# A change to a kernel

A Trainium2 kernel in raw Bass. Each change is traced through the code before it is run; then its result is given, and at the end why.

## The inputs

From the reference program:

~~~python
D_MODEL = 1024
BATCH = 1
SEQ = 1024
DEPTH = 1
D_MIX = 2 * D_MODEL
D_SSM = D_MIX // 2
SSM_HEAD_DIM = 64
SSM_HEADS = D_SSM // SSM_HEAD_DIM
SSM_GROUPS = 2
SSM_HEADS_PER_GROUP = SSM_HEADS // SSM_GROUPS
D_STATE = 128
D_CONV = 5
CHUNK = 128
D_XBC = D_SSM + 2 * SSM_GROUPS * D_STATE
D_ATTN = D_MIX - D_SSM
ATTN_HEADS = 8
ATTN_HEAD_DIM = D_ATTN // ATTN_HEADS // 2
ATTN_V_DIM = 2 * ATTN_HEAD_DIM
Q_BLOCK = 128
D_IN_PROJ = D_SSM + D_XBC + 2 * SSM_HEADS + 4 * D_ATTN
ALPHA = (2.0 * DEPTH) ** 0.25
BETA = (8.0 * DEPTH) ** -0.25
LN_EPS = 1e-5
RMS_EPS = 1e-5
_first_inputs = first_inputs
_narrow_inputs = first_inputs
CHUNK_2 = 64
D_MIX_2 = D_MODEL
HEAD_DIM = 64
GROUP_W = D_MIX_2 // 4
A_GROUPS = GROUP_W // HEAD_DIM
A_BLOCK = 128
B_HEADS = GROUP_W // HEAD_DIM
B_PREV_CHUNKS = 8
B_BAND = (B_PREV_CHUNKS + 1) * CHUNK_2
REL_CLIP = 128
C_HEADS = GROUP_W // HEAD_DIM
IDX_HEADS = 8
IDX_DIM = 64
TOPK_MAX = 256
T5_BUCKETS = 32
T5_MAX_DIST = 128
N_MEM = 256
def setup_inputs(seed=0):
    out = dict(first_inputs(seed))
    for name, value in second_inputs(seed + 1).items():
        if name != "x":
            out[name + "_2"] = value
    for name, value in third_inputs(seed + 2).items():
        if name != "x":
            out[name + "_3"] = value
    return out
def setup_inputs(seed=0):
    import zlib
    import numpy as np
    out = dict(_drawn_inputs(seed))
    spreads = {}
    factors = {'sinks_3': 2.82, 'norm_mlp_g_3': 2.714}
    for name, (base, spread) in spreads.items():
        noise = np.random.default_rng([zlib.crc32(name.encode()), seed]).standard_normal(out[name].shape)
        drawn = base * np.exp(spread * noise) if base else spread * noise
        out[name] = __import__('jax').numpy.asarray(drawn.astype(out[name].dtype))
    for name, factor in factors.items():
        out[name] = (out[name] * factor).astype(out[name].dtype)
    return out
~~~

## The kernel

This version passes the check below. Parts that the changes do not touch are left out, as marked.

~~~python
import math
from contextlib import ExitStack
import concourse.bass as bass
from concourse import mybir
P = 128
D = 1024
S = 1024
ST = S // P
KT = D // P
F32 = mybir.dt.float32
F32R = mybir.dt.float32r
ALU = mybir.AluOpType
# ... lines 13 to 16 left out
HD = 64
# ... lines 18 to 84 left out
class Transfers:
    def __init__(self, S, name, lanes, order=()):
        self.sems, self.values, self.n = [S[f"{name}{i}"] for i in range(lanes)], [0] * lanes, 0
        self.order = list(order)
        self.at = {x: (self.sems[i % lanes], 16 * (i // lanes + 1)) for i, x in enumerate(self.order)}
# ... lines 90 to 135 left out
    for half in range(2):
# ... lines 137 to 179 left out
    sp, S, L, dr, m = K.sp, K.S, K.loads, K.dr, K.p1
# ... lines 181 to 207 left out
def split_hi(K, item):
    a, S, m = K.a, K.S, K.p1
    a.wait_ge(*K.loads[("nat", item)])
    if item >= 4:
        a.wait_ge(S["nat_mm"], ST * (item // 2 - 1))
    a.activation(m.whi[item % 4], m.stage[item % 2], ACT.Copy).then_inc(S["nw_hi"], 1)
def split_lo(K, item):
    v, S, m = K.v, K.S, K.p1
    v.wait_ge(S["nw_hi"], item + 1)
    v.tensor_tensor(m.wlo[item % 4], m.stage[item % 2], m.whi[item % 4], ALU.subtract).then_inc(S["nw_lo"], 1)
def dve_norm(K):
    v, S, m = K.v, K.S, K.p1
# ... lines 220 to 225 left out
    def turned_lo(st):
        v.wait_ge(S["ln_hi"], st + 1)
        cols = slice(st * P, (st + 1) * P)
        v.tensor_tensor(K.hTlo[:, :, cols], by_k(K.pair[3]), K.hThi[:, :, cols], ALU.subtract).then_inc(S["ln_lo"], 1)
# ... lines 230 to 264 left out
    a, S, m = K.a, K.S, K.p1
# ... lines 266 to 288 left out
    pe, S, m = K.pe, K.S, K.p1
# ... lines 290 to 315 left out
def pool_norm(K):
    g, S, m = K.g, K.S, K.p1
    g.wait_ge(S["half"], 1)
    def saved(n):
        w, half = NAT[n // ST]
# ... lines 321 to 324 left out
    for st in range(ST):
        g.wait_ge(S["ln_var"], st + 1)
        s = K.stat[st][:, 14:15]
        g.tensor_tensor(s, s, K.half, ALU.pow).then_inc(S["ln_rstd"], 1)
# ... lines 329 to 343 left out
    for name, _, _ in ROW_KINDS:
# ... lines 345 to 354 left out
def act_item(K, n):
    if n >= len(ITEM0):
        return
    K.a.wait_ge(*K.loads[("item", n)])
# ... lines 359 to 363 left out
def dve_item(K, n):
# ... lines 365 to 367 left out
    K.v.tensor_tensor(K.it_lo[n % 2], K.it_stage[n % 2], K.it_hi[n % 2], ALU.subtract).then_inc(K.S["it_lo"], 1)
def item_quarter(K, n, pair, q):
    half, ks = q // 2, range(4 * (q % 2), 4 * (q % 2) + 4)
    ss = slice(half * 512, (half + 1) * 512)
# ... lines 372 to 379 left out
    sp, S, L, dr, m = K.sp, K.S, K.loads, K.dr, K.p2
# ... lines 381 to 397 left out
def pe_conv(K):
    pe, S, m = K.pe, K.S, K.p2
    def item(n):
# ... lines 401 to 442 left out
def act_conv(K):
    a, S, m = K.a, K.S, K.p2
# ... lines 445 to 453 left out
    for r in range(14):
# ... lines 455 to 467 left out
        if 0 <= silu < 12:
# ... lines 469 to 473 left out
            a.activation(to, m.acc[silu % 3], ACT.Silu, bias=K.convb[:, tile:tile + 1]).then_inc(S["conv_silu"], 1)
# ... lines 475 to 482 left out
        if r == 2:
# ... lines 484 to 486 left out
            a.activation(u, u, ACT.Exp, scale=-1.0).then_inc(S["dt_u"], 1)
# ... lines 488 to 495 left out
def dve_conv(K):
    v, S, vs, m = K.v, K.S, K.vs, K.p2
# ... lines 498 to 531 left out
    for r in range(12):
        tile = CONV_TILES[r]
        if r == 8:
# ... lines 535 to 537 left out
            v.tensor_tensor(K.to_end, K.bank[7][:, 0:256].rearrange("p (s n) -> p s n", s=ST), K.cum, ALU.subtract).then_inc(S["cum_sub"], 1)
# ... lines 539 to 568 left out
    g, S, m = K.g, K.S, K.p2
# ... lines 570 to 597 left out
    pe, S = K.pe, K.S
# ... lines 599 to 609 left out
def act_quarters(K, ks):
    a, S, qk = K.a, K.S, K.p3.qk
    for k in ks:
        x = k // 2
        if k % 2:
# ... lines 615 to 617 left out
            a.activation(qk[x % 3][0], K.bank[x % 2], ACT.Copy, scale=HD ** -0.5 if k // 4 % 2 == 0 else 1.0).then_inc(S["qk_hi"], 1)
        if k % 4 == 3:
            act_item(K, QK_ITEM + k // 4 + 2)
def dve_quarters(K, ks):
    v, S = K.v, K.S
    for k in ks:
        x = k // 2
        if k % 2:
# ... lines 626 to 628 left out
            hi, lo = K.p3.qk[x % 3]
            if k // 4 % 2 == 0:
                v.scalar_tensor_tensor(lo, K.bank[x % 2], HD ** -0.5, hi, ALU.mult, ALU.subtract).then_inc(S["qk_lo"], 1)
            else:
                v.tensor_tensor(lo, K.bank[x % 2], hi, ALU.subtract).then_inc(S["qk_lo"], 1)
# ... lines 634 to 636 left out
    sp, S, L, m = K.sp, K.S, K.loads, K.p3
# ... lines 638 to 661 left out
        for part in range(2):
# ... lines 663 to 684 left out
def pe_turned(K, c):
    pe, S, m = K.pe, K.S, K.p3
    pe.wait_ge(S["sc_misc"], K.misc_order.index(("turn", c)))
# ... lines 688 to 691 left out
def pe_scan(K):
    pe, S, m = K.pe, K.S, K.p3
# ... lines 694 to 707 left out
    def gathered(use, ch, scaled):
# ... lines 709 to 712 left out
        pe.wait_ge(S["sc_scaled"], scaled)
# ... lines 714 to 731 left out
        for half in range(2):
# ... lines 733 to 779 left out
    a, S, m = K.a, K.S, K.p3
# ... lines 781 to 784 left out
        for part, (table, mask) in enumerate(((K.dtA_hi, K.upper), (K.dtA_lo, K.upper), (K.dtA_hi, K.lower))):
# ... lines 786 to 834 left out
def pool_scan(K):
    g, S, m = K.g, K.S, K.p3
# ... lines 837 to 839 left out
    def scaled(r):
# ... lines 841 to 846 left out
        g.tensor_tensor(by_head(m.scaled), by_head(m.xs[r % 2]), per_head(K.dt_end, ch, d), ALU.mult).then_inc(S["sc_scaled"], 1)
    def weights(c, gr):
# ... lines 849 to 851 left out
        else:
            g.wait_ge(S["sc_misc"], K.misc_order.index(("cb", c)) + 1)
# ... lines 854 to 873 left out
    for c in range(ST + 1):
        if c < ST - 1:
            scaled(ST + c)
        if c:
            s = K.stat[c - 1][:, 2:4]
            g.wait_ge(S["sc_ms"], c)
            g.tensor_tensor(s, s, K.half.to_broadcast([P, 2]), ALU.pow).then_inc(S["sc_rms"], 1)
# ... lines 881 to 884 left out
        for done in range(c - 1, c) if 0 < c < ST - 1 else range(ST - 2, ST) if c == ST else ():
            g.wait_ge(S["sc_misc"], K.misc_order.index(("turn", done)) + 1)
            K.stores.start(g, ("y", done), K.yT_dram[0:KT, :, done * P:(done + 1) * P].rearrange("k p s -> p k s"), m.outT if done < ST - 1 else m.E)
def lambda_dots(K):
    v, S, lq = K.v, K.S, K.p4.lq
# ... lines 890 to 899 left out
def dve_scan(K):
    v, S, vs, m = K.v, K.S, K.vs, K.p3
# ... lines 902 to 910 left out
    def faded(use, ch, d):
        v.wait_ge(S["sc_m"], K.misc_order.index(use) + 1)
# ... lines 913 to 938 left out
        half = slice(gr * 512, (gr + 1) * 512)
# ... lines 940 to 957 left out
    v.tensor_tensor(K.dtA_lo, K.dtA, K.dtA_hi, ALU.subtract).then_inc(S["dtA_lo"], 1)
    for b in range(ST):
        ch = ST - 1 - b
        dve_quarters(K, QK_PLAN[b][0])
        if b:
# ... lines 963 to 966 left out
            v.wait_ge(S["sc_misc"], K.misc_order.index(("boff", b)) + 1)
# ... lines 968 to 981 left out
    for c in range(ST + 1):
# ... lines 983 to 988 left out
        if 0 < c < ST:
# ... lines 990 to 992 left out
            else:
                v.wait_ge(S["sc_m"], K.misc_order.index(("turn", c - 2)) + 1)
            v.tensor_tensor(by_head(m.y[c % 2]), by_head(K.pair[3]), per_head(K.from_start, c, 0), ALU.mult).then_inc(S["sc_misc"], 1)
        if c < ST:
# ... lines 997 to 999 left out
            if c:
                v.wait_ge(S["sc_misc"], K.misc_order.index(("off", c)) + 1)
# ... lines 1002 to 1017 left out
    S = K.S
# ... lines 1019 to 1022 left out
    for part in range(2):
# ... lines 1024 to 1026 left out
    sp, S, L, dr, m = K.sp, K.S, K.loads, K.dr, K.p4
# ... lines 1028 to 1045 left out
        for part in range(2):
# ... lines 1047 to 1049 left out
    for half in range(2):
# ... lines 1051 to 1061 left out
    pe, S, m = K.pe, K.S, K.p4
# ... lines 1063 to 1109 left out
def act_att(K):
    a, S, m = K.a, K.S, K.p4
    for r in range(UNITS + 5):
# ... lines 1113 to 1127 left out
        if r < UNITS:
            s = K.stat[r % 12]
            for i, mp in enumerate((m.map0[r % 3], m.map1[r % 2])):
                a.wait_ge(S["att_shift"], 2 * r + i + 1)
                a.activation(mp, mp, ACT.Exp, bias=s[:, i:i + 1], scale=-1.0, accum_out=s[:, 2 + i:3 + i]).then_inc(S["att_exp"], 1)
# ... lines 1133 to 1139 left out
    v, S, vs, m = K.v, K.S, K.vs, K.p4
# ... lines 1141 to 1187 left out
def pool_att(K):
    g, S, m = K.g, K.S, K.p4
    for u in range(UNITS + 1):
        if u < UNITS:
            s = K.stat[u % 12][:, 8:9]
            g.wait_ge(S["att_ms"], u + 1)
            g.tensor_tensor(s, s, K.half, ALU.pow).then_inc(S["att_root"], 1)
# ... lines 1195 to 1202 left out
    S = K.S
    e.wait_ge(S["att_y"], UNITS)
    e.wait_ge(S["att_yc"], UNITS)
    for half in range(14, 16):
# ... lines 1207 to 1209 left out
    sp, S, L, m = K.sp, K.S, K.loads, K.p5
# ... lines 1211 to 1222 left out
    a, S, m = K.a, K.S, K.p5
# ... lines 1224 to 1243 left out
def dve_group(K, g):
    v, S, m = K.v, K.S, K.p5
# ... lines 1246 to 1258 left out
    v.tensor_tensor(m.ylo[g % 2], m.ystage[g % 2], m.yhi[g % 2], ALU.subtract).then_inc(S["og_lo"], 1)
def sp_out1(K):
    sp, S, L, m = K.sp, K.S, K.loads, K.p5
# ... lines 1262 to 1279 left out
    pe, S, m = K.pe, K.S, K.p5
# ... lines 1281 to 1299 left out
    for n, kind in TAIL1:
# ... lines 1301 to 1317 left out
def act_out1(K):
    a, S, m = K.a, K.S, K.p5
# ... lines 1320 to 1324 left out
    for n, kind in TAIL1:
        if kind == "half":
            if n == 0:
                a.wait_ge(*K.loads["bcol"])
# ... lines 1329 to 1339 left out
def pool_out1(K):
    g, S, m = K.g, K.S, K.p5
    att_over(K, g)
    for st in range(ST):
        for i in range(2):
            g.wait_ge(S[("pj_var", "pj_var2")[i]], st + 1)
            s = K.stat[(2 * st + i) % 12][:, 14:15]
            g.tensor_tensor(s, s, K.half, ALU.pow).then_inc(S[("pj_std", "pj_std2")[i]], 1)
        g.wait_ge(S["pj_h2"], st + 1)
        K.stores.start(g, ("b1p", st), K.b2in_dram[st * P:(st + 1) * P, :], m.h2[st % 4])
def dve_out1(K):
    v, S, vs, m = K.v, K.S, K.vs, K.p5
# ... lines 1352 to 1393 left out
    v.wait_ge(*K.loads["bcol"])
    vs.mark(v.tensor_scalar(K.bcol8, K.bcol, HD ** -0.5, None, ALU.mult))
    v.wait_ge(vs.sem, vs.n)
    def low(st):
        cols = slice(st * P, (st + 1) * P)
        v.wait_ge(S["pj_hT"], st + 1)
        v.tensor_tensor(K.h2lo[:, :, cols], by_k(turn_pair(K, st)), K.h2hi[:, :, cols], ALU.subtract).then_inc(S["pj_hlo"], 1)
# ... lines 1401 to 1430 left out
EARLY_K = 6
# ... lines 1432 to 1436 left out
def act_part_y(K, q, out):
    a, S, o = K.a, K.S, K.project["b2p"]
    src, hi, _ = part_y(K, q, out)
# ... lines 1440 to 1448 left out
    a.activation(hi, src, ACT.Copy).then_inc(S["py_hi"], 1)
def dve_part_y(K, q, out):
    v, S = K.v, K.S
    src, hi, lo = part_y(K, q, out)
    v.wait_ge(*S.at("py_hi", 2 * q + out + 1))
    v.tensor_tensor(lo, src, hi, ALU.subtract).then_inc(S["py_lo"], 1)
def act_part_w(K, c):
    a, S, o = K.a, K.S, K.project["b2p"]
    ks = slice(K_ORDER[2 * c], K_ORDER[2 * c] + 2)
    for half in range(2):
# ... lines 1459 to 1461 left out
def dve_part_w(K, c):
    v, S, o = K.v, K.S, K.project["b2p"]
    ks = slice(K_ORDER[2 * c], K_ORDER[2 * c] + 2)
    for half in range(2):
        v.wait_ge(*S.at("pw_hi", 2 * c + half + 1))
        v.tensor_tensor(o.wlo[half][:, ks], o.w[half][:, ks], o.whi[half][:, ks], ALU.subtract).then_inc(S["pw_lo"], 1)
# ... lines 1468 to 1476 left out
    sp, S, L, o = K.sp, K.S, K.loads, K.project[p]
# ... lines 1478 to 1489 left out
def pe_project(K, p):
    pe, S, o = K.pe, K.S, K.project[p]
    for r in range(ST + 2):
# ... lines 1493 to 1500 left out
        if r < ST:
# ... lines 1502 to 1506 left out
            for c in range(KT // 2):
# ... lines 1508 to 1511 left out
                for half in range(2):
                    for j in (2 * c, 2 * c + 1):
                        hi = o.yhi[q % 2][:, j, cols]
                        lo = o.out_lo[:, j - EARLY_K, r * P:(r + 1) * P] if out else o.ylo[q][:, j, cols]
# ... lines 1516 to 1519 left out
def dve_project(K, p):
    v, S, vs, o = K.v, K.S, K.vs, K.project[p]
# ... lines 1522 to 1524 left out
    for r in range(ST + 1):
# ... lines 1526 to 1554 left out
        if r < ST:
# ... lines 1556 to 1562 left out
            if o.bias is not None:
                if r == 0:
                    v.wait_ge(*K.loads[(p, "bias")])
# ... lines 1566 to 1568 left out
    a, S, o = K.a, K.S, K.project[p]
# ... lines 1570 to 1588 left out
    g, S, o = K.g, K.S, K.project[p]
# ... lines 1590 to 1609 left out
    sp, S, L, dr, m = K.sp, K.S, K.loads, K.dr, K.p1
# ... lines 1611 to 1616 left out
    pe, S = K.pe, K.S
# ... lines 1618 to 1625 left out
def act_rows(K, i):
    a, S = K.a, K.S
    name, n, x, w, _ = row_pieces(K)[i]
# ... lines 1629 to 1631 left out
    sp, S, L = K.sp, K.S, K.loads
# ... lines 1633 to 1635 left out
    for name, _, _ in ROW_KINDS:
# ... lines 1637 to 1641 left out
    sp, S, L, m = K.sp, K.S, K.loads, K.p2
# ... lines 1643 to 1645 left out
    pe, S, m = K.pe, K.S, K.p2
# ... lines 1647 to 1661 left out
    a, S, m = K.a, K.S, K.p2
# ... lines 1663 to 1668 left out
def dve_memory(K):
    v, S, m = K.v, K.S, K.p2
    v.wait_ge(S["mem_hi"], 1)
    v.tensor_tensor(m.mk[1], K.bank[6], m.mk[0], ALU.subtract).then_inc(S["mem_lo"], 1)
def sp_memory_out(K):
    sp, S, L, m = K.sp, K.S, K.loads, K.p2
    sp.wait_ge(S["mem_lo"], 1)
    sp.wait_ge(S["mem_out"], 3)
    for part in range(2):
# ... lines 1678 to 1680 left out
    for part in range(2):
        e.wait_ge(*K.loads[("mk_out", part)])
    e.wait_ge(*K.loads["mv_out"])
ITEMS2 = [("ik", 0)] + [("iq", i) for i in range(4)] + [(k, i) for k in ("v", "u", "z", "bg", "mg", "dg", "bq", "bk", "bv", "mq", "dq", "dk", "dv") for i in range(2)]
COLS2 = {"u": 0, "v": 256, "z": 512, "bq": 768, "bk": 1024, "bv": 1280, "bg": 1536, "dq": 1792, "dk": 2048, "dv": 2304, "dg": 2560,
         "iq": 2816, "ik": 3328, "mq": 3400, "mg": 3656}
FIRST2 = 5
PARTED = ("ik", "iq", "bq", "bk", "mq", "dq", "dk")
# ... lines 1689 to 1696 stand in the diff
    return HD + IDX_HEADS if ITEMS2[n][0] == "ik" else P
def plan_two():
    quarters = [("q", x, part) for x in range(2 * FIRST2, len(HALVES2)) for part in range(2)]
    scores = [("s", n) for n in range(len(IDX_UNITS))]
    plan = [("iw",)]
    turns = {ITEM_AT[(k, i)]: (k, i) for k in ("v", "bv", "dv") for i in range(2)}
    due = []
    for c, q in enumerate(quarters):
# ... lines 1705 to 1712 left out
        n, half = HALVES2[q[1]]
        if q[2] and half and n in turns:
            due.append((c + 1, ("t",) + turns[n]))
        if q[2] and half and ITEMS2[n] == ("bg", 0):
            due += [(c, ("mix", 0)), (c + 2, ("mix", 1))]
    return plan + [event for _, event in due]
PLAN2 = plan_two()
MISC2 = [e for e in PLAN2 if e[0] in ("iw", "t", "mix")]
def stage_uses():
    return [(n, part) for n, (kind, _) in enumerate(ITEMS2) for part in range(1 if kind in "vuz" else 2 if kind in PARTED or kind in ("bv", "dv") else 1)]
USES2 = stage_uses()
RING2, SPARE2 = 6, 4
FIRST_USES = sum(n < FIRST2 for n, _ in USES2)
# ... lines 1726 to 1729 left out
def stage_free(K, e, n, part):
    j = USES2.index((n, part))
    if j < FIRST_USES:
        return
    m, was = USES2[j - (FIRST_USES if j < FIRST_USES + RING2 else RING2)]
    kind, i = ITEMS2[m]
    if kind in ("ik", "iq"):
        for to in range(2):
            e.wait_ge(*K.stores[("stack", m, was, to)])
    elif kind in ("u", "z"):
        e.wait_ge(K.S["sg_used"], 2 * i + (1 if kind == "u" else 2))
    elif kind == "v" or (kind in ("bv", "dv") and was == 0):
        e.wait_ge(K.S["p1_turned"], MISC2.index(("t", kind, i)) + 1)
    else:
        e.wait_ge(*K.stores[("pass", m, was)])
def row2(K, n, part, exact):
    return (K.t2.ring_r if exact else K.t2.ring)[stage_at(n, part)]
def weights2(K, n):
    m = K.t2
    return (m.hi_x[n - 2], m.lo_x[n - 2]) if 2 <= n < FIRST2 else (m.hi[n % 2], m.lo[n % 2])
def items_done(K, e, n):
    e.wait_ge(K.S["p1_mm"], HALF_AT[(n, 1)] + 1)
def sp_item2(K, n):
    if n >= len(ITEMS2):
        return
    kind, i = ITEMS2[n]
    m = rows_of(n)
    if n:
        K.sp.wait_ge(K.S["w2_lo"], n)
    K.loads.start(K.sp, ("item2", n), K.t2.stage[:, :, 0:m], columns(K.w2, COLS2[kind] + i * P, m))
def act_item2(K, n):
    a, m = K.a, rows_of(n)
    if n >= len(ITEMS2):
        return
# ... lines 1764 to 1772 stand in the diff
    if n >= len(ITEMS2):
# ... lines 1774 to 1791 stand in the diff
    n, half = HALVES2[x]
    if x in (FIRST2, FIRST2 + 1):
        return {FIRST2: 6, FIRST2 + 1: 5}[x]
    return n + 2 if n >= FIRST2 and half else None
def next_items():
    at, out = 0, {}
    for x in range(len(HALVES2)):
        n = following_item(x)
        if x == FIRST2 + 1:
            out[x] = [5, 6]
        elif x != FIRST2 and n is not None and n < len(ITEMS2):
            out[x] = [n]
    return out
SPLIT_AFTER = next_items()
def pe_half_quarter(K, x, part):
    pe, S, m = K.pe, K.S, K.t2
    n, half = HALVES2[x]
    hi, lo = weights2(K, n)
    w = rows_of(n)
    ss = slice(half * 512, (half + 1) * 512)
    if part == 0:
        if x < FIRST2 or (n >= FIRST2 and half == 0):
# ... lines 1814 to 1821 stand in the diff
            last = pe.matmul(K.bank[x % 2][0:w], a[:, k, 0:w], b[:, k, ss], start=part == 0 and i == 0, stop=part == 1 and i == 11)
            i += 1
    if part:
        last.then_inc(S["p1_mm"], 1)
GELU, SILU = ACT.Gelu_apprx_tanh, ACT.Silu
def act_half(K, x):
    a, S = K.a, K.S
    n, half = HALVES2[x]
    kind, i = ITEMS2[n]
    w, bank = rows_of(n), K.bank[x % 2]
# ... lines 1832 to 1860 stand in the diff
    sp, S, L, dr, m = K.sp, K.S, K.loads, K.dr, K.t2
    project_one_over(K, sp)
    L.start(sp, "sgu_g", m.g, rows(dr["a_ln_g_2"][0]))
    L.start(sp, "sgu_b", m.b, rows(dr["a_ln_b_2"][0]))
    L.start(sp, "sgu_ws", m.wsT, dr["a_ws_2_turned"])
    for kk in range(2):
        for r in range(2):
            L.start(sp, ("sgu_bs", kk, r), m.bs[r * HD:(r + 1) * HD, kk], rows(dr["a_bs_2"][0][2 * kk + r], HD))
    for n in range(FIRST2, len(ITEMS2)):
# ... lines 1870 to 1874 left out
        if n == ITEM_AT[("mq", 0)]:
            attention_queries(K, K.m_band, (2, 3))
        if n == ITEM_AT[("mq", 1)]:
# ... lines 1878 to 1880 left out
        if ITEMS2[n][0] in ("dq", "dk"):
            attention_keys(K, K.m_band, [n - ITEM_AT[("dq", 0)]])
def pe_two(K):
    pe, S, m = K.pe, K.S, K.t2
    pe.wait_ge(S["pj_hT"], ST)
    pe.wait_ge(S["pj_hlo"], ST)
    for x in range(FIRST2, 2 * FIRST2):
        for part in range(2):
            pe_half_quarter(K, x, part)
    for event in PLAN2:
# ... lines 1891 to 1907 left out
        else:
# ... lines 1909 to 1911 left out
            if event[0] == "iw":
                pe.wait_ge(S["p1_act"], HALF_AT[(0, 1)] + 1)
                for st in range(ST):
                    last = pe.transpose(K.bank[6][:, st * IDX_HEADS:(st + 1) * IDX_HEADS], m.iwT[HD:HD + IDX_HEADS, st * P:(st + 1) * P], K.eye[HD:HD + IDX_HEADS, HD:HD + IDX_HEADS])
            elif event[0] == "t":
                n = ITEM_AT[event[1:]]
                pe.wait_ge(S["p1_act"], HALF_AT[(n, 1)] + 1)
# ... lines 1919 to 1928 left out
def act_two(K):
    a, S, m = K.a, K.S, K.t2
    for x in range(FIRST2, 2 * FIRST2):
        act_half(K, x)
    for event in PLAN2:
# ... lines 1934 to 1942 left out
        elif event[0] in ("iw", "t"):
            a.wait_ge(S["p1_turned"], misc2(K, event) + 1)
            if event[0] == "iw":
                a.activation(K.iw.rearrange("p s h -> p (s h)"), K.bank[6][:, 0:ST * IDX_HEADS], ACT.Copy, scale=(IDX_HEADS * HD) ** -0.5).then_inc(S["p1_read"], 1)
# ... lines 1947 to 1949 left out
            else:
                n = ITEM_AT[event[1:]]
                stage_free(K, a, n, 1)
                a.activation(row2(K, n, 1, False), K.pair[3], ACT.Copy).then_inc(S["p1_read"], 1)
def sgu_norm(K):
    v, S, vs, m = K.v, K.S, K.vs, K.t2
# ... lines 1956 to 1963 left out
    v.tensor_scalar(m.rstd, m.stats[:, :, 7], LN_EPS, None, ALU.add).then_inc(S["sgu_var"], 1)
    for name in ("sgu_g", "sgu_b"):
        v.wait_ge(*K.loads[name])
    v.wait_ge(S["sgu_std"], 1)
    for st in range(ST):
        vs.mark(v.scalar_tensor_tensor(m.vn[:, st], m.vn[:, st], m.stats[:, st, 6:7], m.g, ALU.subtract, ALU.mult))
        v.wait_ge(vs.sem, vs.n)
        v.scalar_tensor_tensor(m.vn[:, st], m.vn[:, st], m.rstd[:, st:st + 1], m.b, ALU.mult, ALU.add).then_inc(S["sgu_vn"], 1)
        if st % 2:
            yield
class TopK:
    def __init__(self, K):
        self.K, self.steps = K, self.run()
        self.cost = [2 * (t + 1) * P / 960 + 0.2 for t in range(2, ST) for _ in range(TOPK // 8 + 1)]
        self.credit = 0.0
    def run(self):
        K = self.K
        v, S, vs = K.v, K.S, K.vs
        for t, view in K.sel.items():
            v.wait_ge(S["sel"], t - 1)
            for i in range(TOPK // 8):
                top = K.tops[i % 2]
                vs.mark(v.max(top, view))
                v.wait_ge(vs.sem, vs.n)
                vs.mark(v.match_replace(view, top, view, TAKEN))
# ... lines 1989 to 1997 left out
    def pump(self, us, scored):
        self.credit += us
        while self.cost and self.credit >= self.cost[0] and ST - 1 - (len(self.cost) - 1) // (TOPK // 8 + 1) <= scored:
            self.credit -= self.cost[0]
            self.step()
        self.credit = min(self.credit, 4.0)
def dve_two(K, top):
    v, S, vs, m = K.v, K.S, K.vs, K.t2
    for x in range(FIRST2, 2 * FIRST2):
        dve_half(K, x)
    norm, scored = iter(()), 0
    for event in PLAN2:
# ... lines 2010 to 2022 stand in the diff
            width = (t + 1) * P
            r, wcol, sel = m.relu[n % 3][:, 0:width], K.iw[:, t, h:h + 1], K.sel[t]
            if n == 0:
                v.wait_ge(S["p1_read"], misc2(K, ("iw",)) + 1)
            v.wait_ge(S["ix_relu"], n + 1)
            top.credit -= 0.4
# ... lines 2029 to 2033 left out
            if h == IDX_HEADS - 1:
                v.wait_ge(S["ix_add"], n + 1)
                v.memset(sel[0:HD, width - HD:width], MASKED).then_inc(S["sel"], 1)
                scored = t
        elif event[0] == "mix":
            kk = event[1]
            for _ in norm:
# ... lines 2041 to 2047 left out
            for kind in ("u", "z"):
                n = ITEM_AT[(kind, kk)]
                v.wait_ge(S["p1_act"], HALF_AT[(n, 1)] + 1)
                v.tensor_tensor(y, y, row2(K, n, 0, False), ALU.mult).then_inc(S["sg_used"], 1)
                v.wait_ge(S["sg_used"], 2 * kk + (1 if kind == "u" else 2))
def pool_two_first(K):
    g, S, m = K.g, K.S, K.t2
    project_one_over(K, g)
# ... lines 2056 to 2062 stand in the diff
                    out, rr = m.ik[part][to * HD:(to + 1) * HD], slice(0, HD)
                else:
                    out, rr = m.iq[2 * ITEMS2[n][1] + to][part * HD:(part + 1) * HD], slice(to * HD, (to + 1) * HD)
                K.stores.start(g, ("stack", n, part, to), out.bitcast(F32), src[rr].bitcast(F32))
        for item in SPLIT_AFTER.get(x, ()):
            pool_item2(K, item)
def pool_two(K):
    g, S, m = K.g, K.S, K.t2
    pool_two_first(K)
    for event in PLAN2:
        if event[0] == "q" and event[2]:
# ... lines 2074 to 2093 stand in the diff
            K.stores.start(g, ("pass", n, 1), K.pass_dram[event[1]][:, :, event[2] * P:(event[2] + 1) * P].rearrange("s p e -> p s e"), row2(K, n, 1, False).rearrange("p (s e) -> p s e", e=P))
        elif event[0] == "mix":
            kk = event[1]
            g.wait_ge(S["sg_used"], 2 * kk + 2)
            K.stores.start(g, ("b2y", kk), K.yT2_dram[kk], m.mixed[kk])
def store_order_two():
    order = [("stack", n, part, to) for n in range(FIRST2) for part in range(2) for to in range(2)]
    for event in PLAN2:
        if event[0] == "q" and event[2]:
            n, half = HALVES2[event[1]]
            kind, _ = ITEMS2[n]
# ... lines 2105 to 2114 left out
        for part in ([1] if kind in ("bv", "dv") else range(PASSED[kind])):
# ... lines 2116 to 2118 left out
def attention_queries(K, A, heads=range(4)):
    sp, L = K.sp, K.loads
    pass_stored(K, sp, A.kind + "q")
    for h in heads:
        rr = slice(h % 2 * HD, (h % 2 + 1) * HD)
        for part in range(2):
            L.start(sp, (A.kind, "q", h, part), A.q[h][part * HD:(part + 1) * HD].bitcast(F32), K.pass_dram[A.kind + "q"][h // 2, part][rr])
def attention_keys(K, A, heads=range(4)):
# ... lines 2127 to 2133 left out
        for part in range(2):
# ... lines 2135 to 2153 left out
def sp_attend(K):
    sp, S, L = K.sp, K.S, K.loads
    sp.wait_ge(S["p1_mm"], len(HALVES2))
# ... lines 2157 to 2167 left out
    for half in range(2):
        L.start(sp, ("b2p", "w", half), o.w[half], o.w_dram[:, half * 512:(half + 1) * 512].rearrange("(k p) n -> p k n", p=P))
    for q in range(2):
        sp_quarter(K, q)
def stage_of(K, u):
    return (K.m_band, K.m_mem, K.m_dsa)[u // A_UNITS], u % A_UNITS % 4, u % A_UNITS // 4
# ... lines 2174 to 2180 stand in the diff
        if u < ALL_UNITS:
            A, h, t = stage_of(K, u)
            bank, before = C.score_banks[u]
            width = C.widths[u]
            if t == 0:
                for part in range(2):
# ... lines 2187 to 2205 left out
        if u >= 0:
# ... lines 2207 to 2214 left out
            products(pe, out, [(val, C.turned[u % 3][:, i]) for i, val in enumerate(A.vals(h, t))]).then_inc(S["at_av"], 1)
def act_attend(K):
    a, S, C = K.a, K.S, K.attend
    for r in range(ALL_UNITS + 3):
        u = r - 1
        if 0 <= u < ALL_UNITS:
            e, s = C.maps[u % 4][:, 0:C.widths[u]], K.stat[u % 12]
            a.wait_ge(S["at_one"], u + 1)
            a.activation(e, e, ACT.Copy, scale=s[:, 2:3]).then_inc(S["at_scaled"], 1)
        u = r
        if u < ALL_UNITS:
            a.wait_ge(S["at_shift"], u + 1)
            e, s = C.maps[u % 4][:, 0:C.widths[u]], K.stat[u % 12]
            a.activation(e, e, ACT.Exp, bias=s[:, 0:1], scale=-1.0, accum_out=s[:, 1:2]).then_inc(S["at_exp"], 1)
# ... lines 2229 to 2237 left out
def dve_attend(K, top):
    v, S, vs, C = K.v, K.S, K.vs, K.attend
    def row_free(i):
        n, part = USES2[-RING2:][i]
        if ITEMS2[n][0] in ("bv", "dv") and part == 0:
            v.wait_ge(S["p1_turned"], misc2(K, ("t",) + ITEMS2[n]) + 1)
        else:
            v.wait_ge(*K.stores[("pass", n, part)])
    for r in range(ALL_UNITS + 6):
        u = r
        if u < ALL_UNITS:
            A, h, t = stage_of(K, u)
# ... lines 2250 to 2256 stand in the diff
            width = C.widths[u]
            e, s = C.maps[u % 4][:, 0:width], K.stat[u % 12]
            bias, bank = A.bias(h, t), bank_span(K, C.score_banks[u][0], width)
            if t == 0 and bias is not None:
                v.wait_ge(*K.loads[(A.kind, "table", h)])
                tab, x = A.table[:, h], (BAND if A.kind == "b" else S_LEN)
# ... lines 2263 to 2267 left out
            if A.sel and t in K.sel:
                n = 4 * (t - 2) + h
                v.wait_ge(S["at_mask"], n + 1)
                bias = C.mask[n % 2][:, 0:width]
# ... lines 2272 to 2276 left out
            if bias is None:
                v.tensor_scalar(e, bank, -1.0, 3e38, ALU.mult, ALU.min, accum_out=s[:, 0:1]).then_inc(S["at_shift"], 1)
            else:
                v.tensor_tensor_reduce(e, bank, bias, -1.0, 3e38, ALU.add, ALU.min, s[:, 0:1]).then_inc(S["at_shift"], 1)
# ... lines 2281 to 2294 left out
def pool_attend(K):
    g, S, C = K.g, K.S, K.attend
    def mask(n):
        if not 0 <= n < 4 * len(K.sel):
            return
        A, t, h = K.m_dsa, 2 + n // 4, n % 4
# ... lines 2301 to 2308 left out
        g.tensor_tensor(C.mask[n % 2][:, 0:(t + 1) * P], A.bias(h, t), K.sel[t], ALU.add).then_inc(S["at_mask"], 1)
    g.wait_ge(S["half"], 2)
    for u in range(ALL_UNITS):
        if u < ALL_UNITS:
            s = K.stat[u % 12]
            g.wait_ge(S["at_exp"], u + 1)
            g.tensor_tensor(s[:, 2:3], s[:, 1:2], K.minus, ALU.pow).then_inc(S["at_one"], 1)
        mask(u + 2 - K.m_dsa.u0 - 8)
        if u in (A_UNITS + 4, 2 * A_UNITS + 4):
            A = stage_of(K, u - 5)[0]
# ... lines 2319 to 2326 left out
    at, before, out = 0, {}, []
    for i, n in enumerate(sizes):
        at += at % n
        bank = lo + at % (hi - lo)
        at += n
        prior = [before[b] for b in range(bank, bank + n) if b in before]
# ... lines 2333 to 2339 left out
    for _ in range(n):
        next(steps, None)
NH, NKV, W2 = 8, 2, 512
HV = KT // 2
PAD3 = CONV3 - 1
def tap_steps(K):
    v, S, vs, m = K.v, K.S, K.vs, K.m3
# ... lines 2347 to 2363 left out
    sp, S, L, dr, m = K.sp, K.S, K.loads, K.dr, K.m3
# ... lines 2365 to 2381 left out
def pe_gate(K):
    pe, S, m = K.pe, K.S, K.m3
    project_over(K, pe, "b2p")
    for i in range(4):
# ... lines 2386 to 2395 left out
        for h in (2 * i, 2 * i + 1):
# ... lines 2397 to 2401 left out
            products(pe, K.bank[4 + h % 4][:, 0:WIN_LEN], [(m.tab[:, h:h + 1].to_broadcast([32, P]), m.hot)]).then_inc(S["win_mm"], 1)
def act_gate(K):
    a, S, m = K.a, K.S, K.m3
# ... lines 2405 to 2416 left out
    g, S, m = K.g, K.S, K.m3
# ... lines 2418 to 2426 left out
def dve_gate(K, taps):
    v, S, vs, m = K.v, K.S, K.vs, K.m3
# ... lines 2429 to 2444 left out
    v.tensor_tensor(m.bias, m.bias, over(m.win, 1, NH), ALU.add).then_inc(S["g3_small"], 1)
def pe_qkv3(K):
    pe, S, m = K.pe, K.S, K.m3
# ... lines 2448 to 2463 left out
def act_qkv3(K):
    a, S, m = K.a, K.S, K.m3
    a.wait_ge(S["q3_edge"], 2)
    for r in range(ST + 2):
# ... lines 2468 to 2475 left out
        if r < ST:
# ... lines 2477 to 2484 left out
            a.activation(m.sq[r % 3], pair[:, 0:640], ACT.Square, scale=HD ** -0.5).then_inc(S["q3_sq"], 1)
# ... lines 2486 to 2488 left out
    v, S, vs, m = K.v, K.S, K.vs, K.m3
# ... lines 2490 to 2518 left out
    pe, S, m, n = K.pe, K.S, K.m3, mix_number(st)
# ... lines 2520 to 2523 left out
    pe, S, m = K.pe, K.S, K.m3
# ... lines 2525 to 2560 left out
    a, S, m, n = K.a, K.S, K.m3, mix_number(st)
# ... lines 2562 to 2573 left out
        c, half, ks = place
# ... lines 2575 to 2577 left out
def dve_out_weights(K, r):
    place = out_weights(K, r, K.v)
    if place:
        c, half, ks = place
        K.v.wait_ge(*K.S.at("o3_whi", c + 1))
        K.v.tensor_tensor(K.m4.wlo[half][:, ks], K.slot[1 + half][:, ks], K.m4.whi[half][:, ks], ALU.subtract).then_inc(K.S["o3_wlo"], 1)
# ... lines 2584 to 2588 left out
def dve_parts(K, st):
    m, mixT = K.m4, K.m3.mixT
    K.v.wait_ge(*K.S.at("n3_mix", 2 * st + 1))
    K.v.tensor_tensor(mix_lo(K, st)[:, 0:HV], mixT[:, 0:HV, st * P:(st + 1) * P], m.mhi[st % 2][:, 0:HV], ALU.subtract).then_inc(K.S["n3_mlo"], 1)
def act_window(K):
    a, S, m = K.a, K.S, K.m3
    N = ST * NH
    for r in range(N + 2):
# ... lines 2597 to 2608 left out
        if u < N:
            h, st, n, _ = window(u)
            s, e = K.stat[(2 * st) % 12], m.maps[u % 4][:, 0:n * P]
            a.wait_ge(*S.at("wn_shift", u + 1))
            a.activation(e, e, ACT.Exp, bias=s[:, h:h + 1], scale=-1.0, accum_out=s[:, 8 + h:9 + h]).then_inc(S["wn_exp"], 1)
# ... lines 2614 to 2627 left out
    g, S = K.g, K.S
# ... lines 2629 to 2639 left out
    v, S, m = K.v, K.S, K.m3
# ... lines 2641 to 2644 left out
    v, S, m = K.v, K.S, K.m3
# ... lines 2646 to 2653 left out
def dve_window(K, taps):
    v, S, vs, m, c = K.v, K.S, K.vs, K.m3, K.m3n
# ... lines 2656 to 2661 left out
    for r in range(N + 1):
# ... lines 2663 to 2666 left out
        if u < N:
            h, st, n, _ = window(u)
# ... lines 2669 to 2674 left out
            if h == NH - 1:
                v.wait_ge(*S.at("wn_exp", u + 1))
                v.tensor_tensor(s[:, 0:NH], s[:, 0:NH], m.neg_sink, ALU.subtract).then_inc(S["wn_sink"], 1)
# ... lines 2678 to 2703 left out
    sp, S, L, n, m = K.sp, K.S, K.loads, K.m3n, K.m4
# ... lines 2705 to 2716 left out
def pe_out3(K):
    pe, S, n, m = K.pe, K.S, K.m3n, K.m4
# ... lines 2719 to 2725 left out
    def part(r, conv):
        hi, lo, first = m.mhi[r % 2], mix_lo(K, r), HV if conv else 0
        pe.wait_ge(*S.at("n3_mlo", 2 * r + conv + 1))
        for half in range(2):
# ... lines 2730 to 2754 left out
def act_out3(K):
    a, S, n, m = K.a, K.S, K.m3n, K.m4
# ... lines 2757 to 2768 left out
    for r in range(ST + 2):
# ... lines 2770 to 2775 left out
        if st >= 0:
            a.wait_ge(*S.at("o3_turned", st + 1))
            a.activation(m.hi[:, :, st * P:(st + 1) * P], by_k(K.pair[2]), ACT.Copy).then_inc(S["o3_hi"], 1)
def pool_out3(K):
    g, S, n = K.g, K.S, K.m3n
# ... lines 2781 to 2794 left out
def dve_out3(K):
    v, S, vs, n, m = K.v, K.S, K.vs, K.m3n, K.m4
# ... lines 2797 to 2807 left out
    def mixed(st):
# ... lines 2809 to 2811 left out
        v.tensor_tensor(mix_lo(K, st)[:, HV:KT], by_k(K.bank[6 + st % 2]), m.mhi[st % 2][:, HV:KT], ALU.subtract).then_inc(S["n3_mlo"], 1)
# ... lines 2813 to 2828 left out
    for r in range(ST + 2):
# ... lines 2830 to 2850 left out
        if st >= 0:
            v.wait_ge(*S.at("o3_hi", st + 1))
            cols = slice(st * P, (st + 1) * P)
            v.tensor_tensor(m.lo[:, :, cols], by_k(K.pair[2]), m.hi[:, :, cols], ALU.subtract).then_inc(S["o3_lo"], 1)
# ... lines 2855 to 2863 left out
    kind, fb, i = K.mlp_uses[n - 4]
    return K.S.at("ml_relu", FB * fb + i + 1) if kind == "up" else K.S.at("ml_acc", ST * fb + i + 1)
def item_source(K, n):
    kind, fb = ITEMS[n]
# ... lines 2868 to 2873 left out
    sp, S, L, m = K.sp, K.S, K.loads, K.m5
# ... lines 2875 to 2877 left out
def pe_mlp(K):
    pe, S, m = K.pe, K.S, K.m5
    pe.wait_ge(*S.at("o3_lo", ST))
    for n, (kind, fb) in enumerate(ITEMS):
        hi, lo = item_tiles(m.whi[n % 2], n), item_tiles(m.wlo[n % 2], n)
        pe.wait_ge(*S.at("ml_wlo", n + 1))
        act_hi, act_lo = m.act[fb % 3]
        if kind == "up":
            for f in range(FB):
                pair, cols = K.pair[K.mlp_uses.index((kind, fb, f)) % 4], slice(f * P, (f + 1) * P)
                pe.wait_ge(*mlp_emptied(K, (kind, fb, f)))
                for half in range(2):
                    ss = slice(half * 512, (half + 1) * 512)
                    last = parts_products(pe, pair[:, ss], [((hi[:, k, cols], lo[:, k, cols]), (K.m4.hi[:, k, ss], K.m4.lo[:, k, ss])) for k in range(KT)])
                last.then_inc(S["ml_up"], 1)
        else:
            pe.wait_ge(*S.at("ml_alo", FB * (fb + 1)))
            for st in range(ST):
                pair, cols = K.pair[K.mlp_uses.index((kind, fb, st)) % 4], slice(st * P, (st + 1) * P)
                pe.wait_ge(*mlp_emptied(K, (kind, fb, st)))
                for half in range(2):
                    ss = slice(half * 512, (half + 1) * 512)
                    last = parts_products(pe, pair[:, ss], [((act_hi[:, k, cols], act_lo[:, k, cols]), (hi[:, k, ss], lo[:, k, ss])) for k in range(FB)])
                last.then_inc(S["ml_down"], 1)
def weights_split(K, n, hi, lo):
    e, S, m = (K.a if hi else K.v), K.S, K.m5
    if n >= len(ITEMS):
        return
    if hi:
# ... lines 2907 to 2910 left out
        e.activation(m.whi[n % 2], m.stage[n % 2], ACT.Copy).then_inc(S["ml_whi"], 1)
    if lo:
        e.wait_ge(*S.at("ml_whi", n + 1))
        e.tensor_tensor(m.wlo[n % 2], m.stage[n % 2], m.whi[n % 2], ALU.subtract).then_inc(S["ml_wlo"], 1)
def act_mlp(K):
    a, S, m = K.a, K.S, K.m5
    a.wait_ge(*S.at("o3_lo", ST))
    weights_split(K, 0, True, False)
    for n, (kind, fb) in enumerate(ITEMS):
# ... lines 2920 to 2935 left out
def dve_mlp(K):
    v, S, m = K.v, K.S, K.m5
    v.wait_ge(*S.at("o3_lo", ST))
    weights_split(K, 0, False, True)
    for n, (kind, fb) in enumerate(ITEMS):
        if kind == "up":
            for f in range(FB):
# ... lines 2943 to 2947 left out
                v.tensor_tensor(m.act[fb % 3][1][:, f], tmp, m.act[fb % 3][0][:, f], ALU.subtract).then_inc(S["ml_alo"], 1)
# ... lines 2949 to 2968 left out
def block_one_memory(nc, K):
    dram = lambda name, shape, dtype=F32: nc.dram_tensor(name, shape, dtype).ap()
    K.h_dram, K.xs_dram, K.yb_dram = dram("h_spill", (S_LEN, D)), dram("x_spill", (ST, P, D)), dram("y_backward", (ST, P, D))
    K.nat_dram = {w: dram(f"{w}_spill", (ST, P, D)) for w in "zvg"}
    K.qk_dram, K.yT_dram = dram("qk_spill", (2 * A_HEADS, 2, P, S_LEN)), dram("yT_spill", (2 * KT, P, S_LEN))
    top = Space(nc, "b1", K.slots0, TOP)
    K.hThi, K.hTlo = top.take("hThi", [P, KT, S_LEN], F32R), top.take("hTlo", [P, KT, S_LEN], F32R)
    narrow0 = top.at
    a, m = Space(nc, "b1ln", narrow0, TOP), Part()
    K.p1 = m
    m.stage = a.several("stage", 2, [P, 4, 512])
# ... lines 2980 to 2986 left out
    K.row_dram = {name: dram(f"{name}_row", (n, length)) for name, n, length in ROW_KINDS}
    K.wide_dram = {name: dram(f"{name}_wide", (n, P, length)) for name, n, length in ROW_KINDS}
    a = Space(nc, "b1item", narrow0, TOP)
    K.it_stage, K.it_hi, K.it_lo = a.several("stage", 2, [P, KT, P]), a.several("hi", 2, [P, KT, P], F32R), a.several("lo", 2, [P, KT, P], F32R)
    rest0 = a.at
    a, m = Space(nc, "b1ssm", rest0, TOP), Part()
    K.p2 = m
    K.BT, K.CT, K.B = a.take("BT", [P, GROUPS, S_LEN]), a.take("CT", [P, GROUPS, S_LEN]), a.take("B", [P, ST, GROUPS * STATE])
    steps0 = a.at
    steps = [a.take(n, [P, ST, 2 * HEADS]) for n in ("dt", "dtA", "cum", "to_end", "from_start", "carry", "dt_end", "spare")]
    K.dt, K.dtA, K.cum, K.to_end, K.from_start, K.carry, K.dt_end, K.spare = steps
    K.dtA_hi, K.dtA_lo = (Space(nc, "b1dtA", steps0 + i * 4 * ST * 2 * HEADS, TOP).take(n, [P, ST, 2 * HEADS], F32R) for i, n in ((2, "hi"), (3, "lo")))
    K.bias32, K.A32, K.Dsk = a.take("bias32", [P, 32]), a.take("A32", [P, 32]), a.take("Dsk", [P, HEADS])
# ... lines 3000 to 3036 left out
def block_two_memory(nc, K):
# ... lines 3038 to 3068 left out
    def stage(kind, order, k0, last):
        A = Part()
# ... lines 3071 to 3086 left out
    C = K.attend = Part()
# ... lines 3088 to 3242 left out
def vector_program(K):
# ... lines 3244 to 3248 left out
    top = TopK(K)
# ... lines 3250 to 3313 left out
~~~

## The check

Each version is built for the chip and then run in the instruction-level simulator with its race detector on. The run must end, and the outputs must be finite and agree with the reference within bounds. A version can fail by a data race, a semaphore race, a deadlock, NaN or inf, wrong values, a read of memory that it has not written, or a refusal by the build. The simulator fills memory that was never written with NaN and refuses most reads of bytes that still belong to an earlier tile.

## Change 1, to the kernel above

~~~diff
--- before.py
+++ after.py
@@ -1689,8 +1689,8 @@
 PASSED = {"bq": 2, "bk": 2, "mq": 2, "dq": 2, "dk": 2, "bg": 1, "mg": 1, "dg": 1, "bv": 1, "dv": 1}
 HALVES2 = [(n, 0) for n in range(FIRST2)] + [(n, 1) for n in range(FIRST2)] + [(n, h) for n in range(FIRST2, len(ITEMS2)) for h in range(2)]
 HALF_AT = {nh: x for x, nh in enumerate(HALVES2)}
-PARTED_BY = [sum(ITEMS2[n][0] in PARTED for n, _ in HALVES2[:x + 1]) for x in range(len(HALVES2))]
 ITEM_AT = {item: n for n, item in enumerate(ITEMS2)}
+LOW_BY_POOL = [n for n, (kind, _) in enumerate(ITEMS2) if n >= FIRST2 and kind in PARTED]
 IDX_UNITS = [(t, h) for t in range(2, ST) for h in range(IDX_HEADS)]
 LATE2 = 3
 def rows_of(n):
@@ -1764,9 +1764,6 @@
     if n >= FIRST2:
         items_done(K, a, {5: 1, 6: 0}.get(n, n - 2))
     a.wait_ge(*K.loads[("item2", n)])
-    scaled = [i for i, item in enumerate(ITEMS2) if item[0] in ("bq", "mq", "dq")]
-    if n in scaled:
-        a.wait_ge(K.S["w2_scaled"], scaled.index(n) + 1)
     a.activation(weights2(K, n)[0][:, :, 0:m], K.t2.stage[:, :, 0:m], ACT.Copy).then_inc(K.S["w2_hi"], 1)
 def dve_item2(K, n):
     v, m = K.v, rows_of(n)
@@ -1774,18 +1771,11 @@
         return
     hi, lo = (w[:, :, 0:m] for w in weights2(K, n))
     v.wait_ge(K.S["w2_hi"], n + 1)
-    if ITEMS2[n][0] in ("bq", "mq", "dq"):
-        v.scalar_tensor_tensor(lo, K.t2.stage[:, :, 0:m], HD ** -0.5, hi, ALU.mult, ALU.subtract).then_inc(K.S["w2_lo"], 1)
-    else:
-        v.tensor_tensor(lo, K.t2.stage[:, :, 0:m], hi, ALU.subtract).then_inc(K.S["w2_lo"], 1)
+    v.tensor_tensor(lo, K.t2.stage[:, :, 0:m], hi, ALU.subtract).then_inc(K.S["w2_lo"], 1)
 def pool_item2(K, n):
     g, m = K.g, K.t2
     w = rows_of(n)
     hi, lo = (x[:, :, 0:w] for x in weights2(K, n))
-    if ITEMS2[n][0] in ("bq", "mq", "dq"):
-        g.wait_ge(*K.loads[("item2", n)])
-        g.tensor_scalar(m.stage[:, :, 0:w], m.stage[:, :, 0:w], HD ** -0.5, None, ALU.mult).then_inc(K.S["w2_scaled"], 1)
-        g.wait_ge(K.S["w2_scaled"], [i for i, item in enumerate(ITEMS2) if item[0] in ("bq", "mq", "dq")].index(n) + 1)
     g.wait_ge(K.S["w2_hi"], n + 1)
     g.tensor_tensor(lo, m.stage[:, :, 0:w], hi, ALU.subtract).then_inc(K.S["w2_lo"], 1)
 def following_item(x):
@@ -1814,8 +1804,8 @@
             pe.wait_ge(S["w2_lo"], n + 1)
         if x >= 2:
             pe.wait_ge(S["p1_act"], x - 1)
-            if ITEMS2[HALVES2[x - 2][0]][0] in PARTED:
-                pe.wait_ge(S["p1_dve"], PARTED_BY[x - 2])
+            if x - 2 < 2 * FIRST2:
+                pe.wait_ge(S["p1_dve"], x - 1)
     i = 0
     for k in range(4 * part, 4 * part + 4):
         for a, b in ((hi, K.h2hi), (hi, K.h2lo), (lo, K.h2hi)):
@@ -1832,29 +1822,36 @@
     ss = slice(half * 512, (half + 1) * 512)
     if half == 0:
         stage_free(K, a, n, 0)
+        if n in LOW_BY_POOL:
+            stage_free(K, a, n, 1)
     a.wait_ge(S["p1_mm"], x + 1)
     if kind == "ik":
         a.activation(K.t2.iwT[HD:w, ss], bank[HD:w], ACT.Identity, bias=K.bcol[HD:w, n:n + 1])
-    bias = (K.bcol8 if kind in ("bq", "mq", "dq") else K.bcol)[0:w, n:n + 1]
+    scaled = kind in ("bq", "mq", "dq")
+    bias, scale = (K.bcol8 if scaled else K.bcol)[0:w, n:n + 1], HD ** -0.5 if scaled else 1.0
     func = GELU if kind in ("u", "v") else SILU if kind in ("z", "bg", "mg", "dg") else ACT.Identity
-    a.activation(row2(K, n, 0, kind in PARTED)[0:w, ss], bank[0:w], func, bias=bias).then_inc(S["p1_act"], 1)
+    if n in LOW_BY_POOL:
+        a.activation(row2(K, n, 1, False)[:, ss], bank, func, bias=bias, scale=scale)
+    a.activation(row2(K, n, 0, kind in PARTED)[0:w, ss], bank[0:w], func, bias=bias, scale=scale).then_inc(S["p1_act"], 1)
     for item in SPLIT_AFTER.get(x, ()):
         act_item2(K, item)
 def dve_half(K, x):
     v, S = K.v, K.S
     n, half = HALVES2[x]
-    kind, i = ITEMS2[n]
-    if kind in PARTED:
-        w = rows_of(n)
-        ss = slice(half * 512, (half + 1) * 512)
-        if half == 0:
-            stage_free(K, v, n, 1)
-        v.wait_ge(S["p1_act"], x + 1)
-        bias = (K.bcol8 if kind in ("bq", "mq", "dq") else K.bcol)[0:w, n:n + 1]
-        v.scalar_tensor_tensor(row2(K, n, 1, True)[0:w, ss], K.bank[x % 2][0:w], bias, row2(K, n, 0, True)[0:w, ss], ALU.add, ALU.subtract).then_inc(S["p1_dve"], 1)
-    if x < FIRST2:
-        for item in SPLIT_AFTER.get(x, ()):
-            dve_item2(K, item)
+    w = rows_of(n)
+    ss = slice(half * 512, (half + 1) * 512)
+    if half == 0:
+        stage_free(K, v, n, 1)
+    v.wait_ge(S["p1_act"], x + 1)
+    v.scalar_tensor_tensor(row2(K, n, 1, True)[0:w, ss], K.bank[x % 2][0:w], K.bcol[0:w, n:n + 1], row2(K, n, 0, True)[0:w, ss], ALU.add, ALU.subtract).then_inc(S["p1_dve"], 1)
+    for item in SPLIT_AFTER.get(x, ()):
+        dve_item2(K, item)
+def pool_low(K, n):
+    g, S = K.g, K.S
+    i = LOW_BY_POOL.index(n)
+    g.wait_ge(S["p1_act"], HALF_AT[(n, 1)] + 1)
+    g.tensor_tensor(row2(K, n, 1, True), row2(K, n, 1, False), row2(K, n, 0, True), ALU.subtract).then_inc(S["row_lo"], 1)
+    g.wait_ge(S["row_lo"], i + 1)
 def misc2(K, event):
     return MISC2.index(event)
 def sp_two(K):
@@ -2010,13 +2007,12 @@
         if event[0] == "q":
             x, part = event[1:]
             if part:
-                dve_half(K, x)
                 if HALVES2[x] == (ITEM_AT[("u", 0)], 1):
                     v.wait_ge(*K.loads["sgu_ws"])
                     v.memset(m.wsT[HD:P, :, 0:HD], 0.0).then_inc(S["sgu_ws"], 1)
                     norm = sgu_norm(K)
             next(norm, None)
-            top.pump(1.9, scored)
+            top.pump(1.9 if scored < ST - 1 else 2.3, scored)
         elif event[0] == "s":
             n = event[1]
             t, h = IDX_UNITS[n]
@@ -2056,7 +2052,7 @@
     for n in range(FIRST2):
         x = HALF_AT[(n, 1)]
         for part in range(2):
-            g.wait_ge(S["p1_dve"] if part else S["p1_act"], PARTED_BY[x] if part else x + 1)
+            g.wait_ge(S["p1_dve"] if part else S["p1_act"], x + 1)
             src = row2(K, n, part, True)
             for to in range(2):
                 if ITEMS2[n][0] == "ik":
@@ -2074,20 +2070,21 @@
             n, half = HALVES2[event[1]]
             kind, i = ITEMS2[n]
             x = event[1]
+            if half and ITEMS2[n] == ("u", 0):
+                g.wait_ge(S["sgu_var"], 1)
+                g.tensor_tensor(m.rstd, m.rstd, K.half.to_broadcast([P, ST]), ALU.pow).then_inc(S["sgu_std"], 1)
+            for item in SPLIT_AFTER.get(x, ()):
+                pool_item2(K, item)
+            if half and n in LOW_BY_POOL:
+                pool_low(K, n)
             if half and kind in PASSED and kind not in ("bv", "dv"):
                 for part in range(PASSED[kind]):
                     if kind in PARTED:
-                        g.wait_ge(S["p1_dve"], PARTED_BY[x])
                         src = row2(K, n, part, True).bitcast(F32)
                     else:
                         g.wait_ge(S["p1_act"], x + 1)
                         src = row2(K, n, 0, False)
                     K.stores.start(g, ("pass", n, part), K.pass_dram[kind][i, part], src)
-            if half and ITEMS2[n] == ("u", 0):
-                g.wait_ge(S["sgu_var"], 1)
-                g.tensor_tensor(m.rstd, m.rstd, K.half.to_broadcast([P, ST]), ALU.pow).then_inc(S["sgu_std"], 1)
-            for item in SPLIT_AFTER.get(x, ()):
-                pool_item2(K, item)
         elif event[0] == "t" and event[1] != "v":
             n = ITEM_AT[event[1:]]
             g.wait_ge(S["p1_read"], misc2(K, event) + 1)
@@ -2174,7 +2171,6 @@
 def pe_attend(K):
     pe, S, C = K.pe, K.S, K.attend
     pe.wait_ge(S["p1_act"], len(HALVES2))
-    pe.wait_ge(S["p1_dve"], PARTED_BY[-1])
     pe.wait_ge(S["p1_read"], len(MISC2))
     for r in range(ALL_UNITS + 4):
         u = r
@@ -2250,7 +2246,7 @@
             if A.sel and h == 0:
                 while t in K.sel and t not in K.chosen:
                     top.step()
-            top.pump({"b": 2.0, "m": 2.0, "d": 1.5}[A.kind], ST - 1)
+            top.pump({"b": 1.2, "m": 1.2, "d": 1.8}[A.kind], ST - 1)
         u = r
         if u < ALL_UNITS:
             A, h, t = stage_of(K, u)
~~~

### Trace

1. Hunks in order.
- Tables: `PARTED_BY` goes and `LOW_BY_POOL` arrives. It holds 17 to 20 and 23 to 28.
- `act_item2`, `dve_item2`, `pool_item2`: the HD**-0.5 weight scaling and `w2_scaled` go.
- `pe_half_quarter`: the `p1_dve` wait is kept only for x - 2 < 10, with count x - 1.
- `act_half`: an extra ACT write of the full value into part 1 of the ring, and a scale operand.
- `dve_half`: the body becomes unconditional, and the guard `if x < FIRST2` around `dve_item2` goes.
- New `pool_low` with semaphore `row_lo`.
- `dve_two`: no `dve_half` in the plan; the pump value changes.
- `pool_two_first`: the wait count becomes x + 1.
- `pool_two`: sgu_std and the item splits move ahead of the stores, with `pool_low` after them.
- `pe_attend`: one wait goes. `dve_attend`: pump values.

2. Tables. ITEMS2 has 31 entries: 0 ik, 1-4 iq, 5-6 v, 7-8 u, 9-10 z, 11-16 the gates, 17-18 bq, 19-20 bk, 21-22 bv, 23-24 mq, 25-26 dq, 27-28 dk, 29-30 dv. HALVES2 has indices 0-4 = (0..4, 0), 5-9 = (0..4, 1), then 10 = (5, 0) and 11 = (5, 1). The old PARTED_BY[x] for x up to 9 is x + 1, since all five items are PARTED. The replacement count x + 1 in `pool_two_first` therefore has the same value.

3. Scaling. The old form scaled the weights by 1/8 and added `bcol8`. The new form computes `func(scale * bank + bias)` with scale 1/8 and `bcol8`, which matches the ACTIVATE form the Trainium skill gives in "ScalarE: Activation LUTs". Weights split from the unscaled stage give the same product times 8. `dve_half` now uses plain `K.bcol`, and is called by the printed code only for x = 5 to 9, which are ik and iq, never scaled. The values agree.

4. PE bank reuse. For x = 11, x - 2 = 9 < 10, so PE waits for p1_dve >= 10, reached when DVE has done halves 0 to 9. For x = 12 the bank was read by ACT alone, twice. The increment sits on the second activation, and ACT is a strict FIFO, so p1_act >= 11 covers both reads. DVE does not read the bank there, so the PSUM side holds.

5. `pool_low`. For n = 17, ACT writes part 1 as F32 and part 0 rounded. Pool waits for p1_act >= HALF_AT[(17, 1)] + 1 and subtracts in place over the whole row, both operands in SBUF. It then waits for row_lo >= i + 1 before the store is started. The order of LOW_BY_POOL is the order of the plan, so i + 1 counts properly. Ring reuse: ACT now calls `stage_free(K, a, n, 1)` at half 0. For n = 24 part 1 the previous user, six uses back, is (21, 1), a bv turned row whose pass store follows ACT's own earlier "t" event. No cycle appears. Whether `row_lo` is declared lies in left-out lines.

6. Does the missing guard in `dve_half` matter? `following_item(x)` returns None for x = 0 to 4 and 7 to 9, because n < FIRST2. `next_items` gives `out[6] = [5, 6]` through `elif`'s preceding branch `if x == FIRST2 + 1`, and skips x = 5. SPLIT_AFTER is thus empty for 0..5, is [5, 6] at 6, and is empty for 7..9. In the old code the guard x < 5 made the DVE loop do nothing. In the new code `dve_two` runs `dve_half` for x = 5..9, and at x = 6 it calls `dve_item2(K, 5)` and `dve_item2(K, 6)`.

7. Who else splits items 5 and 6? `pool_two_first` loops n in range(5) with x = HALF_AT[(n, 1)]. At n = 1, x = 6, and its unchanged tail `for item in SPLIT_AFTER.get(x, ()): pool_item2(K, item)` runs items 5 and 6 on Pool. The diff changes only the wait line in that function. Both engines therefore do both items.

8. Concrete run for item 5. Items 0-4 leave w2_hi = 5 and w2_lo = 5. ACT at `act_half(6)` runs `act_item2(5)`, writing hi[1] and raising w2_hi to 6. DVE, after its half 6 (p1_dve = 7), waits w2_hi >= 6 and then writes `lo` = lo[1] from stage. Pool waits for p1_act >= 7 and p1_dve >= 7, starts the stack stores, waits w2_hi >= 6, and writes the same lo[1] from the same stage. Pool's p1_dve wait is met before DVE's `dve_item2(5)` is issued, so it does not cover that write. Neither function waits for w2_lo, so nothing orders the two writes. The Trainium overview says engines run in parallel and synchronize only through semaphores.

9. Consequences. DVE's increment makes w2_lo = 6. SP's `sp_item2(6)` waits for `w2_lo` >= 6 and loads item 6 into the single `stage`, while Pool may still be reading stage for item 5. Either engine's increment can meet that wait, so there is a semaphore race too. Items 5 and 6 add four to w2_lo instead of two, so later waits such as `sp_item2(7)` at 7 are met early. Counts are too high rather than too low, so no starvation follows from this.

10. Remaining places. In `pool_two`, `pool_item2` for x >= 10 is the only splitter, because DVE no longer calls `dve_half` there. Moving sgu_std earlier in Pool order needs `sgu_var` from `sgu_norm`, which DVE advances by `next(norm)` and which depends on ACT's gelu output, not on Pool's later steps in the printed lines. The pump values shift only when TopK steps are issued. `pe_attend` loses a p1_dve wait that has no late increments left to cover.

11. Weighing. The duplicated split of items 5 and 6 on DVE and Pool is certain on every schedule. Its first effect is two unordered writes of lo[1], with both engines released by the same w2_hi value. The mixed increments of w2_lo come when those instructions complete, so the semaphore race ranks behind the memory conflict. The forecast is a data race, with a semaphore race as the nearest alternative.

Verdict before the run: it fails with a data race (chance of passing: 4 in 100).

### Result

The version failed with a data race.

~~~text
RaceCondition: Single-core race (core 0)
WRITE(b2h_wlo1_221) without proper synchronization with prior op WRITE(b2h_wlo1_221) which is DVE instruction #1265, but this WRITE is only synchronized with DVE instructions through #1264.
Prior Instruction I-25007 : DVE TensorTensor wait:S[w2_hi]>=6 out=[dt.float32r@b2h_wlo1_221_set:[[1024, 128], [1, 1024]]] in=[dt.float32@b2h_stage_217_set:[[1024, 128], [1, 1024]], dt.float32r@b2h_whi1_219_set:[[1024, 128], [1, 1024]]] op=AluOpType.subtract  update:S[w2_lo]++1
Current Instruction I-2642 :  PL TensorTensor wait:S[w2_hi]>=6 out=[dt.float32r@b2h_wlo1_221_set:[[1024, 128], [1, 1024]]] in=[dt.float32@b2h_stage_217_set:[[1024, 128], [1, 1024]], dt.float32r@b2h_whi1_219_set:[[1024, 128], [1, 1024]]] op=AluOpType.subtract  update:S[w2_lo]++1
~~~

## Trying a fix

Steps 6 to 8 found this fault. DVE instruction #1265 and Pool's I-2642 both write `b2h_wlo1_221` after `w2_hi` >= 6: item 5 split twice. Restoring `if x < FIRST2:` leaves items 5 and 6 to Pool, which splits them in the unchanged `pool_two_first`.

~~~diff
--- before.py
+++ after.py
@@ -1845,6 +1845,7 @@
     v.wait_ge(S["p1_act"], x + 1)
     v.scalar_tensor_tensor(row2(K, n, 1, True)[0:w, ss], K.bank[x % 2][0:w], K.bcol[0:w, n:n + 1], row2(K, n, 0, True)[0:w, ss], ALU.add, ALU.subtract).then_inc(S["p1_dve"], 1)
-    for item in SPLIT_AFTER.get(x, ()):
-        dve_item2(K, item)
+    if x < FIRST2:
+        for item in SPLIT_AFTER.get(x, ()):
+            dve_item2(K, item)
 def pool_low(K, n):
     g, S = K.g, K.S
~~~

With the guard back, DVE no longer splits items 5 and 6, so `lo` has one writer and `w2_lo` rises once per item. The build got past `row_lo`, so that semaphore exists. The `p1_dve` counts end at 10, as their waits need. What remains is a second fault in the parts the run had not reached, such as `pool_low`, the ring reuse or the attention start; the printed waits there seem complete. Chance of passing: 87 in 100.

The patched version passed the check.

The run confirms the fix in the simulator; the patched version was not run on a chip. The patch cures the fault: below `FIRST2` the table `SPLIT_AFTER` is empty, so DVE splits nothing there and Pool keeps items 5 and 6. It gives up no part of the change beyond the dropped guard, and adds no wait. Deleting the DVE loop would do the same. Nothing printed needs a second mend. Of `pool_two_first`, change 1 rewrites the wait line, to a count of the same value; its loop that splits the items is as it was.

## Why change 1 failed

The rule is that engines run in parallel and are ordered only through semaphores; it is in the Trainium skill's overview. Two engines released by one count are not ordered against each other. Before the change the guard protected these lines, since it let the DVE loop see only indices at which the table is empty.

By the code a chip could be harmed too (not run). Both writes carry equal values only while `stage` holds item 5. One increment already lets `sp_item2(6)` reload `stage` under the slower engine. Both item 5 increments make `w2_lo` 7, the count `sp_item2(7)` waits for, so by the printed waits item 7 can be loaded over item 6 in `stage` before item 6 is split.

The trace in hindsight. The forecast was right. Steps 6 to 8 decided it.

Step 4 is false: "read by ACT alone, twice". Half 10 is item 5, a v item outside `LOW_BY_POOL`, so ACT reads the bank once. Step 8 overstates "is met before DVE's `dve_item2(5)` is issued": the wait covers the completion of the preceding DVE instruction and says nothing of issue. Step 10 is false in "Moving sgu_std earlier in Pool order": u is not in `PASSED`, so no store stood before it at that event and Pool's order there is unchanged.

Step 9's semaphore fault is real by the code, and the patched version lacks it. Step 5 rests on left-out declarations of `row_lo` and the ring; the patched version settles those for the simulator.

To carry over. When a change drops a guard around a loop over a shared work table, evaluate the table at each index that caller still visits, and check whether another engine already does the same entries with no semaphore ordering the two.
